# A change to a kernel

A Trainium2 kernel in Tile. Each change is traced through the code before it is run; then its result is given, and at the end why.

## The inputs

From the reference program:

~~~python
D_MODEL = 2048
BATCH = 1
SEQ = 256
DEPTH = 1
N_MIXERS = 2
HEAD_DIM = 128
GDN_QK_HEADS = D_MODEL // HEAD_DIM
GDN_V_HEADS = 2 * GDN_QK_HEADS
GDN_CONV = 4
GDN_CHUNK = 64
GDN_DQK = GDN_QK_HEADS * HEAD_DIM
GDN_DV = GDN_V_HEADS * HEAD_DIM
GDN_CONV_CH = 2 * GDN_DQK + GDN_DV
GDN_IN = GDN_CONV_CH + GDN_DV + 2 * GDN_V_HEADS
NSA_Q_HEADS = D_MODEL // HEAD_DIM
NSA_KV_HEADS = NSA_Q_HEADS // 4
NSA_GROUP = NSA_Q_HEADS // NSA_KV_HEADS
N_BRANCH = 3
CMP_LEN = 32
CMP_STRIDE = 16
SLC_LEN = 64
SLC_TOP = 16
WINDOW = 512
NSA_QBLOCK = 64
NSA_DQ = NSA_Q_HEADS * HEAD_DIM
NSA_DKV = NSA_KV_HEADS * HEAD_DIM
NSA_IN = NSA_DQ + 6 * NSA_DKV + NSA_Q_HEADS * N_BRANCH
_FF_RAW = -(-8 * D_MODEL // 3)
D_FF = -(-_FF_RAW // 256) * 256
ROPE_THETA = 10000.0
POS_OFFSET_MAX = 32768
LN_EPS = 1e-5
NORM_EPS = 1e-6
ALPHA_DN = (2 * DEPTH) ** 0.25
BETA_DN = (8 * DEPTH) ** -0.25
kernel_name = 'hybrid_gdn_nsa_deepnorm_adaln'
~~~

The reference program's inputs, by name, type and shape:

~~~text
x: float32 [1, 256, 2048]
c: float32 [1, 2048]
positions: int32 [1, 256]
mod_w: float32 [1, 2048, 12288]
mod_b: float32 [1, 12288]
ln_g: float32 [1, 2, 2048]
ln_b: float32 [1, 2, 2048]
ffn_w_gu: float32 [1, 2048, 11264]
ffn_w_down: float32 [1, 5632, 2048]
gdn_w_in: float32 [1, 2048, 12352]
gdn_conv_w: float32 [1, 4, 8192]
gdn_a_log: float32 [1, 32]
gdn_dt_bias: float32 [1, 32]
gdn_norm_w: float32 [1, 128]
gdn_w_out: float32 [1, 4096, 2048]
nsa_w_in: float32 [0, 2048, 5168]
nsa_cmp_pe: float32 [0, 2, 32, 128]
nsa_cmp_w1: float32 [0, 2, 4096, 128]
nsa_cmp_w2: float32 [0, 2, 128, 128]
nsa_w_out: float32 [0, 2048, 2048]
~~~

## The kernel

This version passes the check below.

~~~python
from contextlib import ExitStack, contextmanager
from heapq import heappop, heappush
import concourse.bass as bass
import concourse.tile as tile
from concourse import mybir
from concourse._compat import with_exitstack
F32 = mybir.dt.float32
F32R = mybir.dt.float32r
I32 = mybir.dt.int32
AF = mybir.ActivationFunctionType
OP = mybir.AluOpType
PSUM = bass.MemoryType.PSUM
DRAM = bass.MemoryType.DRAM
D = 2048
S = 256
KT = D // 128
FF = 5632
FT = FF // 128
NQ = 4
ALPHA = 2.0 ** 0.25
LN_EPS = 1e-5
NORM_EPS = 1e-6
QSCALE = 128.0 ** -0.5
@with_exitstack
def gdn_layer_kernel(ctx: ExitStack, tc: tile.TileContext, x, c, mod_w, mod_b, ln_g, ln_b,
                     w_gu, w_down, w_in, conv_w, a_log, dt_bias, norm_w, w_out, out):
    nc = tc.nc
    SPLIT, MOD0, MODEVERY = 10, 30.0, 0.95
    MGAP, CGAP0, CGAP, CSTEP = 1.5, 1.0, 2.0, 2.3
    CONV, PAIR, SILU = 0.2, 0.4, 2.4
    GDN, LAGAP, LA1, LA2, LA3, SOLVE, HOP = 3.0, 0.5, 0.3, 0.6, 1.5, 5.4, 0.6
    ALONE, MACW, ZW, OW = 1.5, 1.0, 0.1, 0.3
    consts = ctx.enter_context(tc.tile_pool(name="consts", bufs=1))
    work = ctx.enter_context(tc.tile_pool(name="work", bufs=2))
    stream = ctx.enter_context(tc.tile_pool(name="stream", bufs=1))
    held = ctx.enter_context(tc.tile_pool(name="held", bufs=1))
    psum = ctx.enter_context(tc.tile_pool(name="psum", bufs=1, space=PSUM))
    dram = ctx.enter_context(tc.tile_pool(name="dram", bufs=2, space=DRAM))
    act = nc.scalar.activation
    tt = nc.vector.tensor_tensor
    ts = nc.vector.tensor_scalar
    stt = nc.vector.scalar_tensor_tensor
    mm = nc.tensor.matmul
    tr = nc.tensor.transpose
    @contextmanager
    def at(p):
        old = tc.cur_priority
        tc.cur_priority = int((p + 200) * 1000)
        yield
        tc.cur_priority = old
    tasks = []
    now = [0.0]
    def spawn(t, gen):
        heappush(tasks, (t, len(seq), gen))
        seq.append(gen)
    seq = []
    def drain(but=None):
        while any(x_[2] is not but for x_ in tasks):
            advance(now[0] + 0.1)
    def advance(t):
        now[0] = t
        while tasks and tasks[0][0] <= t:
            t0, i, gen = heappop(tasks)
            with at(t0):
                d = next(gen, None)
            if d is not None:
                heappush(tasks, (t0 + d, i, gen))
    def pj():
        return psum.tile([128, 512], F32, name="pj", tag="pj", bufs=4)
    def tp():
        return psum.tile([128, 512], F32, name="tp", tag="tp", bufs=2)
    def gd():
        return psum.tile([128, 512], F32, name="gd", tag="gd", bufs=2)
    def f32(t):
        return t.bitcast(F32)
    x2 = x.rearrange("b s d -> (b s) d")
    out2 = out.rearrange("b s d -> (b s) d")
    mod_w2 = mod_w.rearrange("l k n -> (l k) n")
    w_in2 = w_in.rearrange("l k n -> (l k) n")
    w_out2 = w_out.rearrange("l k n -> (l k) n")
    w_gu2 = w_gu.rearrange("l k n -> (l k) n")
    w_down2 = w_down.rearrange("l k n -> (l k) n")
    crow = work.tile([16, 128], F32, name="crow", tag="rows", bufs=2)
    nc.sync.dma_start(crow, c.rearrange("b (k p) -> (b k) p", p=128))
    brow = work.tile([128, 128], F32, name="brow", tag="rows", bufs=2)
    nc.sync.dma_start(brow[:96], mod_b.rearrange("l (j p) -> (l j) p", p=128))
    jp = work.tile([128, 128], I32, name="jp", tag="hf", bufs=2)
    nc.gpsimd.iota(jp, pattern=[[1, 128]], base=0, channel_multiplier=-1)
    ident = consts.tile([128, 128], F32, name="ident")
    ts(ident, jp, 0.0, None, op0=OP.is_equal)
    upper = consts.tile([128, 128], F32, name="upper")
    ts(upper, jp, 0.0, None, op0=OP.is_ge)
    ones = upper[:, 127:128]
    mhalf = consts.tile([128, 16], F32, name="mhalf")
    nc.vector.memset(mhalf, -0.5)
    below = consts.tile([128, 128], F32, name="below")
    ts(below, jp, 0.0, -1e30, op0=OP.is_gt, op1=OP.mult)
    pbit = work.tile([128, 1], I32, name="pbit", tag="gw0", bufs=1)
    nc.gpsimd.iota(pbit, pattern=[[0, 1]], base=0, channel_multiplier=1)
    ts(pbit, pbit, 4, 1, op0=OP.logical_shift_right, op1=OP.bitwise_and)
    parity = consts.tile([128, 2], F32, name="parity")
    nc.vector.tensor_copy(parity[:, 1:2], pbit)
    ts(parity[:, 0:1], parity[:, 1:2], -1.0, 1.0, op0=OP.mult, op1=OP.add)
    csil = crow
    act(csil, crow, AF.Silu)
    p = tp()
    tr(p[:, :16], csil, ident[:16, :16])
    cond = consts.tile([128, 16], F32, name="cond")
    nc.vector.tensor_copy(cond, p[:, :16])
    def columns(src, n, name):
        o = consts.tile([128, n], F32, name=name)
        def steps():
            r = work.tile([128, 128], F32, name="prow", tag="rows", bufs=2)
            nc.gpsimd.dma_start(r[:n], src)
            yield 1.5
            p = tp()
            tr(p[:, :n], r[:n], ident[:n, :n])
            nc.vector.tensor_copy(o, p[:, :n])
        return o, steps()
    p = tp()
    tr(p[:, :96], brow[:96], ident[:96, :96])
    modb = consts.tile([128, 96], F32, name="modb")
    nc.vector.tensor_copy(modb, p[:, :96])
    conv_rows = conv_w.rearrange("l t (j p) -> (l t j) p", p=128)
    cw0, cw0_ = columns(conv_rows[0:128, :], 128, "cw0")
    cw1, cw1_ = columns(conv_rows[128:256, :], 128, "cw1")
    cw = [cw0, cw1]
    lng, lng_ = columns(ln_g.rearrange("l t (j p) -> (l t j) p", p=128), 32, "lng")
    lnb, lnb_ = columns(ln_b.rearrange("l t (j p) -> (l t j) p", p=128), 32, "lnb")
    nwc, nwc_ = columns(norm_w, 1, "nwc")
    alogB = consts.tile([128, 32], F32, name="alogB")
    dtB = consts.tile([128, 32], F32, name="dtB")
    def gate_rows():
        nc.gpsimd.dma_start(alogB, a_log.to_broadcast([128, 32]))
        nc.gpsimd.dma_start(dtB, dt_bias.to_broadcast([128, 32]))
        return
        yield
    for t, gen in ((1.0, cw0_), (2.0, cw1_), (4.0, gate_rows()), (16.0, lng_), (18.0, lnb_), (20.0, nwc_)):
        spawn(t, gen)
    xt = [held.tile([128, D], F32, name=f"x{t}", tag=f"o{t}") for t in range(2)]
    pos = [0]
    def wsrc(w, k0, nk, c0, ncol):
        return w[k0 * 128:(k0 + nk) * 128, c0:c0 + ncol].rearrange("(k p) c -> p k c", p=128)
    def load_split(src, shape, n, lead=None):
        a, b = shape
        raw = stream.tile([128, a * b], F32, name="raw", tag="raw", bufs=4)
        with at(n - SPLIT if lead is None else lead):
            nc.sync.dma_start(raw.rearrange("p (a b) -> p a b", a=a), src)
            hi = stream.tile([128, a * b], F32R, name="wh", tag="wh", bufs=4)
            lo = stream.tile([128, a * b], F32R, name="wl", tag="wl", bufs=4)
            act(hi, raw, AF.Copy)
            tt(lo, raw, f32(hi), op=OP.subtract)
        return hi, lo
    class Group:
        def __init__(self, w, c0, hi, lo, nk, done, alloc=pj):
            self.w, self.c0, self.hi, self.lo, self.nk, self.done, self.alloc = w, c0, hi, lo, nk, done, alloc
            self.ps = None
        def chunk(self, k0, lead=None, nk=4, outer=False):
            if self.ps is None:
                self.ps = [self.alloc(), self.alloc()]
            n = pos[0]
            w = [load_split(wsrc(self.w, k0 + 2 * i, 2, self.c0, 512), (2, 512), n + i / 2, lead)
                 for i in range(nk // 2)]
            order = [(kl, t) for kl in range(nk) for t in range(2)]
            if outer or k0 + nk == self.nk:
                order = [(kl, t) for t in range(2) for kl in range(nk)]
            for i, (kl, t) in enumerate(order):
                advance(n + i / 8)
                with at(n + i / 8):
                    k = k0 + kl
                    self.product(self.ps[t], k, t, kl, w, k == 0, k == self.nk - 1)
                    if k == self.nk - 1:
                        self.done(t, self.ps[t])
            pos[0] += nk / 4
        def product(self, ps, k, t, kl, w, start, stop):
            wh, wl = (a[:, (kl % 2) * 512:(kl % 2 + 1) * 512] for a in w[kl // 2])
            sh, sl = self.hi(k, t), self.lo(k, t)
            mm(ps, sh, wh, start=start, stop=False)
            mm(ps, sh, wl, start=False, stop=False)
            mm(ps, sl, wh, start=False, stop=stop)
        def run(self, last=4, first=4):
            self.chunk(0, nk=first, outer=first > 4)
            for k0 in range(first, self.nk - last, 4):
                self.chunk(k0)
            self.chunk(self.nk - last, nk=last)
    class PartGroup(Group):
        def __init__(self, *args, tiles):
            super().__init__(*args)
            self.tiles = tiles
        def chunk(self, k0, lead=None, nk=4):
            n = pos[0]
            ps = [self.alloc(), self.alloc()]
            w = [load_split(wsrc(self.w, k0 + 2 * i, 2, self.c0, 512), (2, 512), n + i / 2, lead)
                 for i in range(nk // 2)]
            for t in range(2):
                for kl in range(nk):
                    i = t * nk + kl
                    advance(n + i * nk / 32)
                    with at(n + i * nk / 32):
                        self.product(ps[t], k0 + kl, t, kl, w, kl == 0, kl == nk - 1)
                with at(n + (t + 1) * nk / 8):
                    if k0 == 0:
                        self.nat = getattr(self, "nat", []) + [self.tiles[t]()]
                        act(self.nat[t], ps[t], AF.Copy)
                    else:
                        tt(self.nat[t], ps[t], self.nat[t], op=OP.add)
                    if k0 + nk == self.nk:
                        self.done(t, None, self.nat[t])
            pos[0] += nk / 4
    sc1 = consts.tile([128, KT], F32, name="sc1")
    sh1 = consts.tile([128, KT], F32, name="sh1")
    sc2 = consts.tile([128, KT], F32, name="sc2")
    sh2 = consts.tile([128, KT], F32, name="sh2")
    ga1 = consts.tile([128, KT], F32, name="ga1")
    ga2 = consts.tile([128, KT], F32, name="ga2")
    def mac(acc, w, k):
        if k == 0:
            return ts(acc, w, cond[:, 0:1], None, op0=OP.mult)
        return stt(acc, w, cond[:, k:k + 1], acc, op0=OP.mult, op1=OP.add)
    def to_columns(p, hw, nb):
        acc = work.tile([128, 256], F32, name="sums", tag="hf", bufs=2)
        act(acc[:, 0:hw], p[:, 0:hw], AF.Copy)
        q = tp()
        for i in range(nb):
            mm(q[:, 4 * i:4 * i + 4], acc[:, i * 128:(i + 1) * 128], ident[:, 0:128:32], start=True, stop=True)
        return q[:, 0:4 * nb].rearrange("p (i j) -> p j i", j=4)
    mod_pairs = mod_w2.rearrange("(k p) (s c) -> p k s c", p=128, c=D)
    def mods_first(k0, nk, tags, t0, gap, by_dve):
        cols, hw = nk * 128, nk * 64
        per = 1024 // cols
        p = tp()
        rest = None
        for u in range(KT // per):
            pool, tag, n = tags[u % len(tags)]
            raw = pool.tile([128, per, 2 * cols], F32, name="mraw0", tag=tag, bufs=n)
            with at(t0 + gap * u):
                for kl in range(per):
                    nc.sync.dma_start(raw[:, kl].rearrange("p (s c) -> p s c", s=2),
                                      mod_pairs[:, per * u + kl, 0:2, k0 * 128:(k0 + nk) * 128])
            with at(t0 + gap * (u + 0.5)):
                for kl in range(per):
                    k = per * u + kl
                    if u in by_dve:
                        if rest is None:
                            rest = work.tile([128, 1024], F32, name="macc", tag="macc", bufs=1)
                            ts(rest[:, 0:2 * cols], raw[:, kl], cond[:, k:k + 1], None, op0=OP.mult)
                        else:
                            stt(rest[:, 0:2 * cols], raw[:, kl], cond[:, k:k + 1], rest[:, 0:2 * cols],
                                op0=OP.mult, op1=OP.add)
                        continue
                    for j in range(4):
                        mm(p[32 * j:32 * j + 32, 0:hw], cond[:, k:k + 1].to_broadcast([128, 32]),
                           raw[:, kl, j * hw:(j + 1) * hw], start=(k == 0), stop=(k == KT - 1))
                if rest is not None and u == max(by_dve) + 1:
                    for j in range(4):
                        mm(p[32 * j:32 * j + 32, 0:hw], ones.to_broadcast([128, 32]),
                           rest[:, j * hw:(j + 1) * hw], start=False, stop=False)
        with at(t0 + gap * (KT // per)):
            qv = to_columns(p, hw, nk // 2)
            def halves(a):
                return a[:, k0:k0 + nk].rearrange("p (h i) -> p h i", h=2)
            stt(halves(sc1), qv[:, 2:4], 1.0, halves(modb[:, 16:32]), op0=OP.add, op1=OP.add)
            tt(halves(sh1), qv[:, 0:2], halves(modb[:, 0:16]), op=OP.add)
    def mods_late(dst, j0, plus, every, pin=False):
        def load(i):
            raw = stream.tile([128, 1024], F32, name="mraw", tag="mraw", bufs=2)
            half, k = divmod(i, KT)
            c0 = j0 * 128 + half * 1024
            nc.sync.dma_start(raw, mod_w2[k * 128:(k + 1) * 128, c0:c0 + 1024])
            return raw
        ahead = [load(0)]
        for i in range(2 * KT):
            half, k = divmod(i, KT)
            if i + 1 < 2 * KT:
                ahead.append(load(i + 1))
            if k == 0:
                acc = work.tile([128, 1024], F32, name="macc", tag="macc", bufs=1)
            yield every / 2
            ins = mac(acc, ahead.pop(0), k)
            if pin and i == 0:
                tc.keep_in_program_order(ins)
            yield every / 2
            if k == KT - 1:
                yield MACW
                p = tp()
                for j in range(4):
                    mm(p[32 * j:32 * j + 32, 0:256], ones.to_broadcast([128, 32]), acc[:, j * 256:(j + 1) * 256],
                       start=True, stop=True)
                qv = to_columns(p, 256, 2)
                j = half * 8
                stt(dst[:, j:j + 8].rearrange("p (j i) -> p j i", j=4), qv, plus,
                    modb[:, j0 + j:j0 + j + 8].rearrange("p (j i) -> p j i", j=4), op0=OP.add, op1=OP.add)
    def h_tiles(tags, names):
        r = {}
        for part in range(2):
            for half in range(2):
                r[part, half] = held.tile([128, 8, 256], F32R, name=f"{names}{part}{half}",
                                          tag=tags[2 * part + half])
        return r
    hT = h_tiles(["h0", "h1", "h2", "h3"], "hT")
    def h_hi(k, t):
        return hT[0, k // 8][:, k % 8, t * 128:(t + 1) * 128]
    def h_lo(k, t):
        return hT[1, k // 8][:, k % 8, t * 128:(t + 1) * 128]
    def affine_split(src, dst, k, scale, shift):
        p = tp()
        for kk in range(2):
            for t in range(2):
                tr(p[:, kk * 256 + t * 128:kk * 256 + (t + 1) * 128],
                   src[t][:, (k + kk) * 128:(k + kk + 1) * 128], ident)
        hh = dst[0, k // 8][:, k % 8:k % 8 + 2, :].rearrange("p a b -> p (a b)")
        hl = dst[1, k // 8][:, k % 8:k % 8 + 2, :].rearrange("p a b -> p (a b)")
        hf = work.tile([128, 512], F32, name="hf", tag="hf", bufs=2)
        for kk in range(2):
            sl = slice(kk * 256, (kk + 1) * 256)
            act(hh[:, sl], p[:, sl], AF.Identity, scale=scale[:, k + kk:k + kk + 1], bias=shift[:, k + kk:k + kk + 1])
        for kk in range(2):
            sl = slice(kk * 256, (kk + 1) * 256)
            ts(hf[:, sl], p[:, sl], scale[:, k + kk:k + kk + 1], shift[:, k + kk:k + kk + 1], op0=OP.mult, op1=OP.add)
        tt(hl, hf, f32(hh), op=OP.subtract)
    gp_ctx = tc.tile_pool(name="gdn", bufs=1)
    gp = gp_ctx.__enter__()
    def tap(i, ct):
        half, o = divmod(i, 2)
        return cw[half][:, o * 64 + ct:o * 64 + ct + 1]
    beta = consts.tile([128, 2, 32], F32, name="beta")
    gc = consts.tile([128, 2, 32], F32, name="gc")
    ngc = consts.tile([128, 2, 32], F32, name="ngc")
    egc = consts.tile([128, 32], F32, name="egc")
    negc = consts.tile([128, 32], F32, name="negc")
    XN = gp.tile([64, 16, 64], F32, name="XN", tag="XN", bufs=1)
    nc.gpsimd.memset(XN[0:32, :, 32:64], 0.0)
    kse = consts.tile([128, 32], F32, name="kse")
    def gates(ps):
        bT = work.tile([128, 256], F32, name="bT", tag="hf", bufs=2)
        act(bT[64:128, :], ps[64:128, 0:256], AF.Copy)
        p = tp()
        for t in range(2):
            tr(p[:, t * 64:(t + 1) * 64], bT[64:128, t * 128:(t + 1) * 128], ident[64:128, 64:128])
        ba = work.tile([128, 2, 64], F32, name="ba", tag="hf", bufs=2)
        nc.vector.tensor_copy(ba, p[:, 0:128].rearrange("p (a b) -> p a b", a=2))
        nA = work.tile([128, 32], F32, name="nA", tag="gw0", bufs=1)
        act(nA, alogB, AF.Exp)
        e = work.tile([128, 2, 32], F32, name="e", tag="gw1", bufs=1)
        act(e, ba[:, :, 0:32], AF.Exp, scale=-1.0)
        ts(e, e, 1.0, None, op0=OP.add)
        nc.vector.reciprocal(beta, e)
        xa = work.tile([128, 2, 32], F32, name="xa", tag="gw2", bufs=1)
        tt(xa, ba[:, :, 32:64], dtB[:, None, :].to_broadcast([128, 2, 32]), op=OP.add)
        ab = work.tile([128, 2, 32], F32, name="ab", tag="gw3", bufs=1)
        stt(ab, xa, -1.0, xa, op0=OP.mult, op1=OP.max)
        en = work.tile([128, 2, 32], F32, name="en", tag="gw1", bufs=1)
        act(en, ab, AF.Exp, scale=-1.0)
        s = work.tile([128, 2, 32], F32, name="s", tag="gw3", bufs=1)
        ts(s, en, 2.0, None, op0=OP.add)
        nc.vector.reciprocal(s, s)
        tt(s, s, en, op=OP.mult)
        s2 = work.tile([128, 2, 32], F32, name="s2", tag="gw1", bufs=1)
        tt(s2, s, s, op=OP.mult)
        q = work.tile([128, 2, 32], F32, name="q", tag="gw4", bufs=1)
        ts(q, s2, 1.0 / 15.0, None, op0=OP.mult)
        for n in (13, 11, 9, 7, 5, 3):
            stt(q, q, 1.0 / n, s2, op0=OP.add, op1=OP.mult)
        stt(q, q, 1.0, s, op0=OP.add, op1=OP.mult)
        ts(xa, xa, 0.0, None, op0=OP.max)
        stt(q, q, 2.0, xa, op0=OP.mult, op1=OP.add)
        stt(q, q, -1.0, nA[:, None, :].to_broadcast([128, 2, 32]), op0=OP.mult, op1=OP.mult)
        p = tp()
        mm(p[:, 0:64], upper, q.rearrange("p a b -> p (a b)"), start=True, stop=True)
        mm(p[:, 64:96], ones.to_broadcast([128, 128]), q[:, 0, :], start=True, stop=True)
        nc.vector.tensor_copy(gc, p[:, 0:64].rearrange("p (a b) -> p a b", a=2))
        ts(ngc, gc, -1.0, None, op0=OP.mult)
        act(egc, gc[:, 1, :], AF.Exp)
        ts(negc, egc, -1.0, None, op0=OP.mult)
        tt(kse, p[:, 64:96], gc[:, 0, :], op=OP.subtract)
        act(kse, kse, AF.Exp)
    kq, knat, rk2, rq2, ik2 = {}, {}, {}, {}, {}
    oq, fo, LA, omq, state_done, state_ends = {}, {}, {}, {}, {}, set()
    def conv_silu(nat, h, ct, dst):
        p = tp()
        for i in range(2):
            for t in range(2):
                tr(p[:, i * 256 + t * 128:i * 256 + (t + 1) * 128], nat[t][:, (h + i) * 128:(h + i + 1) * 128], ident)
        y = gp.tile([128, 512], F32, name="cy", tag="cy", bufs=3)
        for i in range(2):
            o = i * 256
            act(y[:, o:o + 256], p[:, o:o + 256], AF.Copy, scale=tap(3, ct + i))
        for s in (1, 2, 3):
            for i in range(2):
                o = i * 256
                stt(y[:, o + s:o + 256], p[:, o:o + 256 - s], tap(3 - s, ct + i), y[:, o + s:o + 256],
                    op0=OP.mult, op1=OP.add)
        yv = y.rearrange("p (a b) -> p a b", a=2)
        act(yv if dst is None else dst, yv, AF.Silu)
        yield SILU
        return yv
    def evac(t, ps):
        n = gp.tile([128, 512], F32, name="nat", tag="nat", bufs=4)
        act(n, ps, AF.Copy)
        return n
    def qk_pair(q, which, nat, h, ss, both):
        ct0 = (16 if which == 0 else 0) + q * 4
        while q > 1 and q - 2 not in state_ends:
            yield 0.2
        if q not in kq:
            kq[q] = gp.tile([128, 4, 2, 256], F32, name="kq", tag="kq", bufs=2)
        if which == 0 and q not in knat:
            knat[q] = gp.tile([128, 4, 128], F32, name="knat", tag="knat", bufs=2)
        yield from conv_silu(nat, h, ct0 + h, kq[q][:, h:h + 2, which, :])
        p = tp()
        for c in range(2):
            for i in range(2):
                tr(p[:, c * 256 + i * 128:c * 256 + (i + 1) * 128],
                   kq[q][:, h + i, which, c * 128:(c + 1) * 128], ident)
        if which == 0:
            act(knat[q][:, h:h + 2, :], p[:, 0:256].rearrange("p (a b) -> p a b", a=2), AF.Copy)
        for c in range(2):
            for i in range(2):
                src = p[:, c * 256 + i * 128:c * 256 + (i + 1) * 128]
                act(src, src, AF.Square, accum_out=ss[:, c, h + i:h + i + 1])
        both.append(h)
    def qk_norm(q, which, ss, both):
        while len(both) < 2:
            yield 0.2
        ts(ss, ss, NORM_EPS, None, op0=OP.add)
        r = work.tile([128, 2, 4], F32, name="rn", tag=f"rn{which}", bufs=2)
        nc.gpsimd.tensor_tensor(r.rearrange("p a b -> p (a b)"), ss.rearrange("p a b -> p (a b)"),
                                mhalf[:, 0:8], op=OP.pow)
        r2 = work.tile([128, 2, 4, 2], F32, name="rr", tag=f"rr{which}", bufs=2)
        ts(r2, r[:, :, :, None].to_broadcast([128, 2, 4, 2]), 1.0 if which == 0 else QSCALE, None, op0=OP.mult)
        (rk2 if which == 0 else rq2)[q] = r2.rearrange("p a b c -> p a (b c)")
        if which == 0:
            i2 = work.tile([128, 2, 4, 2], F32, name="ik", tag="ik", bufs=2)
            tt(i2, r2, ss[:, :, :, None].to_broadcast([128, 2, 4, 2]), op=OP.mult)
            ik2[q] = i2.rearrange("p a b c -> p a (b c)")
        return
        yield
    def v_pair(q, half, nat, h):
        ct0 = 32 + q * 8 + half * 4
        vT = yield from conv_silu(nat, h, ct0 + h, None)
        while q not in ik2:
            yield 0.2
        p = tp()
        for c in range(2):
            for i in range(2):
                tr(p[:, c * 256 + i * 128:c * 256 + (i + 1) * 128], vT[:, i, c * 128:(c + 1) * 128], ident)
        hq = half * 4 + h
        for c in range(2):
            for i in range(2):
                act(oq[q][:, c, hq + i, :], p[:, c * 256 + i * 128:c * 256 + (i + 1) * 128], AF.Copy,
                    scale=ik2[q][:, c, hq + i:hq + i + 1])
    def la_task(q, c, g, sc):
        kqq, hv, la = kq[q], q * 8, LA[q]
        s0 = c * 8 + g * 4
        dg = gp.tile([128, 4, 128], F32, name="dg", tag="V", bufs=3)
        for i in range(4):
            h = hv + g * 4 + i
            act(dg[:, i, :], below, AF.Identity, bias=gc[:, c, h:h + 1])
        yield LA1
        pb = gd()
        for i in range(4):
            tr(pb[:, i * 128:(i + 1) * 128], dg[:, i, :], ident)
        dm = gp.tile([128, 4, 128], F32, name="dm", tag="V", bufs=3)
        for i in range(4):
            h = hv + g * 4 + i
            act(dm[:, i, :], pb[:, i * 128:(i + 1) * 128], AF.Exp, bias=ngc[:, c, h:h + 1])
        yield LA2
        pk = gd()
        for n in range(2):
            nn = g * 2 + n
            mm(pk[:, n * 256:(n + 1) * 256], kqq[:, nn, 0, c * 128:(c + 1) * 128],
               kqq[:, nn, :, c * 128:(c + 1) * 128], start=True, stop=True)
        for i in range(4):
            h = g * 4 + i
            src = pk[:, (i // 2) * 256:(i // 2 + 1) * 256].rearrange("p (a b) -> p a b", a=2)
            stt(la[:, s0 + i], src, sc[:, 0, c, h:h + 1], dm[:, i, None, :].to_broadcast([128, 2, 128]),
                op0=OP.mult, op1=OP.mult)
    def solve_task(q):
        la = LA[q]
        diag = gp.tile([128, 16, 32], F32, name="diag", tag="diag", bufs=1)
        for b in range(4):
            sl = slice(32 * b, 32 * b + 32)
            act(diag[sl], la[sl, :, 0, sl], AF.Copy)
        LD = gp.tile([128, 32, 32], F32, name="LD", tag="LD", bufs=1)
        nc.vector.transpose(LD.rearrange("p i (d s) -> p i d s", d=2),
                            diag.rearrange("p s i -> p i s")[:, :, None, :].to_broadcast([128, 32, 2, 16]))
        X = gp.tile([128, 32, 16], F32, name="X", tag="X", bufs=1)
        nc.gpsimd.memset(X, 0.0)
        for d in range(2):
            nc.gpsimd.tensor_copy(X.rearrange("p i c -> p (i c)")[:, 16 * d:512:33],
                                  parity[:, d:d + 1].to_broadcast([128, 16]))
        for j in range(31):
            n, m = 31 - j, j // 2 + 1
            tmp = gp.tile([128, 136], F32, name="tmp", tag="tmp", bufs=1)
            tv = tmp[:, 0:n * m].rearrange("p (a b) -> p a b", a=n)
            tt(tv, LD[:, j + 1:32, j:j + 1].to_broadcast([128, n, m]),
               X[:, j, None, 0:m].to_broadcast([128, n, m]), op=OP.mult)
            tt(X[:, j + 1:32, 0:m], X[:, j + 1:32, 0:m], tv, op=OP.subtract)
        XD = gp.tile([128, 16, 32], F32, name="XD", tag="diag", bufs=1)
        nc.vector.transpose(XD.rearrange("p s (c d) -> p c d s", d=2), X.rearrange("p i c -> p c i"))
        XT = gp.tile([128, 16, 32], F32, name="XT", tag="X", bufs=1)
        nc.vector.transpose(XT, XD)
        for b in range(4):
            sl = slice(32 * b, 32 * b + 32)
            act(la[sl, :, 0, sl], XT[sl], AF.Copy)
        for b in range(2):
            sl = slice(32 * b, 32 * b + 32)
            act(XN[sl, :, sl], XD[sl], AF.Copy)
        yield SOLVE + (ALONE if q == NQ - 1 else 0.0)
        ppv = gd().rearrange("p (s c) -> p s c", s=16)
        for s in range(16):
            mm(ppv[32:64, s, :], la[0:32, s, 0, 32:64], XD[0:32, s, :], start=True, stop=True)
            mm(ppv[96:128, s, :], la[64:96, s, 0, 96:128], XD[64:96, s, :], start=True, stop=True)
        nP = gp.tile([128, 16, 32], F32, name="nP", tag="X", bufs=1)
        act(nP[32:64], ppv[32:64], AF.Copy, scale=-1.0)
        act(nP[96:128], ppv[96:128], AF.Copy, scale=-1.0)
        yield HOP
        pxv = gd().rearrange("p (s c) -> p s c", s=16)
        for s in range(16):
            mm(pxv[32:64, s, :], la[32:64, s, 0, 32:64], nP[32:64, s, :], start=True, stop=True)
            mm(pxv[0:32, s, :], nP[32:64, s, :], la[32:64, s, 0, 32:64], start=True, stop=True)
            mm(pxv[64:96, s, :], nP[96:128, s, :], la[96:128, s, 0, 96:128], start=True, stop=True)
        act(XN[32:64, :, 0:32], pxv[32:64], AF.Copy)
        act(la[0:32, :, 0, 32:64], pxv[0:32], AF.Copy)
        act(la[64:96, :, 0, 96:128], pxv[64:96], AF.Copy)
        yield HOP
        nP6 = gp.tile([128, 16, 64], F32, name="nP6", tag="LD", bufs=1)
        for hf in range(2):
            pv = gd().rearrange("p (s c) -> p s c", s=8)
            for i in range(8):
                s = hf * 8 + i
                mm(pv[64:128, i, :], la[0:64, s, 0, 64:128], XN[:, s, :], start=True, stop=True)
            act(nP6[64:128, hf * 8:hf * 8 + 8, :], pv[64:128], AF.Copy, scale=-1.0)
        yield HOP
        for hf in range(2):
            pv = gd().rearrange("p (s c) -> p s c", s=8)
            for i in range(8):
                s = hf * 8 + i
                mm(pv[0:64, i, :], nP6[64:128, s, :], la[64:128, s, 0, 64:128], start=True, stop=True)
            act(la[0:64, hf * 8:hf * 8 + 8, 0, 64:128], pv[0:64], AF.Copy)
        yield HOP
    def state_task(q, g, sc):
        la, kqq, o, hv, om = LA[q], kq[q], oq[q], q * 8, omq[q]
        g4 = slice(g * 4, g * 4 + 4)
        def four(p):
            return p.rearrange("p (a b) -> p a b", a=4)
        pv = gd()
        for i in range(4):
            mm(pv[:, i * 128:(i + 1) * 128], la[:, g * 4 + i, 0, :], o[:, 0, g * 4 + i, :], start=True, stop=True)
        V = gp.tile([128, 4, 128], F32, name="V", tag="V", bufs=3)
        Vs = gp.tile([128, 4, 128], F32, name="Vs", tag="V", bufs=3)
        tt(Vs, four(pv), sc[:, 1, 0, g4, None].to_broadcast([128, 4, 128]), op=OP.mult)
        act(V, four(pv), AF.Copy)
        yield HOP
        ps_ = gd()
        for n in range(2):
            mm(ps_[:, n * 256:(n + 1) * 256], knat[q][:, g * 2 + n, :],
               Vs[:, 2 * n:2 * n + 2, :].rearrange("p a b -> p (a b)"), start=True, stop=True)
        St = gp.tile([128, 4, 128], F32, name="St", tag="St", bufs=1)
        act(St, four(ps_), AF.Copy)
        po = gd()
        for i in range(4):
            mm(po[:, i * 128:(i + 1) * 128], la[:, g * 4 + i, 1, :], V[:, i, :], start=True, stop=True)
        act(o[:, 0, g4, :], four(po), AF.Copy)
        for i in range(4):
            act(po[:, i * 128:(i + 1) * 128], po[:, i * 128:(i + 1) * 128], AF.Square,
                accum_out=om[:, 0, g * 4 + i:g * 4 + i + 1])
        yield HOP
        pks = gd()
        for n in range(2):
            mm(pks[:, n * 256:(n + 1) * 256], kqq[:, g * 2 + n, 0, 128:256],
               St[:, 2 * n:2 * n + 2, :].rearrange("p a b -> p (a b)"), start=True, stop=True)
        for i in range(4):
            h = g * 4 + i
            stt(o[:, 1, h, :], pks[:, i * 128:(i + 1) * 128], negc[:, hv + h:hv + h + 1], o[:, 1, h, :],
                op0=OP.mult, op1=OP.add)
        pq = gd()
        for n in range(2):
            mm(pq[:, n * 256:(n + 1) * 256], kqq[:, g * 2 + n, 1, 128:256],
               St[:, 2 * n:2 * n + 2, :].rearrange("p a b -> p (a b)"), start=True, stop=True)
        Qs = gp.tile([128, 4, 128], F32, name="Qs", tag="V", bufs=3)
        for i in range(4):
            h = hv + g * 4 + i
            act(Qs[:, i, :], pq[:, i * 128:(i + 1) * 128], AF.Copy, scale=egc[:, h:h + 1])
        yield HOP / 2
        pv = gd()
        for i in range(4):
            mm(pv[:, i * 128:(i + 1) * 128], la[:, 8 + g * 4 + i, 0, :], o[:, 1, g * 4 + i, :], start=True, stop=True)
        V2 = gp.tile([128, 4, 128], F32, name="V2", tag="V", bufs=3)
        act(V2, four(pv), AF.Copy)
        yield HOP
        po = gd()
        for i in range(4):
            mm(po[:, i * 128:(i + 1) * 128], la[:, 8 + g * 4 + i, 1, :], V2[:, i, :], start=True, stop=True)
        tt(o[:, 1, g4, :], four(po), Qs, op=OP.add)
        for i in range(4):
            act(V2[:, i, :], o[:, 1, g * 4 + i, :], AF.Square, accum_out=om[:, 1, g * 4 + i:g * 4 + i + 1])
        state_done[q] = state_done.get(q, 0) + 1
    def gdn(q):
        while q not in rq2 or q and q - 1 not in state_ends:
            yield 0.2
        hv, rk, rq = q * 8, rk2[q], rq2[q]
        LA[q] = gp.tile([128, 16, 2, 128], F32, name="LA", tag="LA", bufs=1)
        sc = work.tile([128, 2, 2, 8], F32, name="gsc", tag="gsc", bufs=2)
        tt(sc[:, 0], rk, rk, op=OP.mult)
        tt(sc[:, 0], sc[:, 0], beta[:, :, hv:hv + 8], op=OP.mult)
        tt(sc[:, 1, 0], sc[:, 0, 0], kse[:, hv:hv + 8], op=OP.mult)
        for c in range(2):
            for g in range(2):
                spawn(now[0] + LAGAP * (2 * c + g), la_task(q, c, g, sc))
        yield 3 * LAGAP + LA3
        yield from solve_task(q)
        omq[q] = work.tile([128, 2, 8], F32, name="om", tag="om", bufs=2)
        spawn(now[0] + 0.3, state_task(q, 1, sc))
        yield from state_task(q, 0, sc)
        while state_done.get(q) != 2:
            yield 0.1
        state_ends.add(q)
        f = work.tile([128, 2, 8], F32, name=f"fo{q}", tag=f"fo{q}", bufs=1)
        t = work.tile([128, 2, 8], F32, name="ft", tag="ft", bufs=1)
        tt(t, rq, rq, op=OP.mult)
        tt(t, t, omq[q], op=OP.mult)
        ts(t, t, 1.0 / 128.0, NORM_EPS, op0=OP.mult, op1=OP.add)
        nc.gpsimd.tensor_tensor(f.rearrange("p a b -> p (a b)"), t.rearrange("p a b -> p (a b)"), mhalf, op=OP.pow)
        tt(f, f, rq, op=OP.mult)
        fo[q] = f
    conv_free = [0.0]
    def conv_start():
        t = max(now[0] + CONV, conv_free[0])
        conv_free[0] = t + CSTEP
        return t
    def qk_done(q, which):
        nat = []
        def done(t, ps, n=None):
            nat.append(evac(t, ps) if n is None else n)
            if t == 0:
                return
            both = []
            ss = work.tile([128, 2, 4], F32, name="ss", tag="ss", bufs=2)
            t1 = conv_start()
            for h in (0, 2):
                spawn(t1 + PAIR / 2 * h, qk_pair(q, which, nat, h, ss, both))
            spawn(t1 + PAIR + SILU + 0.6, qk_norm(q, which, ss, both))
        return done
    def v_done(q, half):
        nat = []
        def done(t, ps, n=None):
            nat.append(evac(t, ps) if n is None else n)
            if t == 0:
                return
            if q not in oq:
                oq[q] = held.tile([128, 2, 8, 128], F32, name=f"oq{q}", tag=f"o{q}")
            t1 = conv_start()
            for h in (0, 2):
                spawn(t1 + PAIR / 2 * h, v_pair(q, half, nat, h))
            if half == 1:
                spawn(t1 - CONV + GDN, gdn(q))
        return done
    def oT_places():
        for _ in range(2):
            a = gp.tile([128, 2, 2, 512], F32R, name="oTa", tag="kq", bufs=2)
            for i in range(2):
                yield a[:, i, 0], a[:, i, 1]
        a = gp.tile([128, 4, 2, 512], F32R, name="oTb", tag="LA", bufs=1)
        for i in range(4):
            yield a[:, i, 0], a[:, i, 1]
        for tags in ((("knat", 2), ("knat", 2)), (("V", 3), ("V", 3)), (("X", 1), ("diag", 1)), (("V", 3), ("St", 1)),
                     (("cy", 3), ("cy", 3)), (("nat", 4), ("nat", 4)), (("nat", 4), ("nat", 4))):
            yield tuple(gp.tile([128, 512], F32R, name="oTc", tag=t, bufs=n) for t, n in tags)
        a = gp.tile([128, 2, 512], F32R, name="oTd", tag="LD", bufs=1)
        yield a[:, 0], a[:, 1]
    oT = {}
    places = oT_places()
    def o_task(k2):
        p = tp()
        for i in range(2):
            q, h = divmod(2 * k2 + i, 8)
            for t in range(2):
                tr(p[:, i * 256 + t * 128:i * 256 + (t + 1) * 128], oq[q][:, t, h, :], ident)
        oT[k2] = tuple(a.rearrange("p (a b) -> p a b", a=2) for a in next(places))
        split_into(*oT[k2], p, nwc)
    z_count = {}
    def z_done(q, half):
        def apply(t, n):
            while q not in fo:
                yield 0.5
            for i in range(4):
                h = half * 4 + i
                stt(oq[q][:, t, h, :], oq[q][:, t, h, :], fo[q][:, t, h:h + 1],
                    n[:, i * 128:(i + 1) * 128], op0=OP.mult, op1=OP.mult)
            if t == 1:
                for i in range(2):
                    while len(oT) < q * 4 + half * 2 + i or len(fo) < NQ:
                        yield 0.3
                    yield OW
                    o_task(q * 4 + half * 2 + i)
        def done(t, ps):
            n = gp.tile([128, 512], F32, name="nat", tag="nat", bufs=4)
            act(n, ps, AF.Silu)
            spawn(now[0] + ZW, apply(t, n))
        return done
    def split_into(hi, lo, src, scale=None):
        sv = src.rearrange("p (a b) -> p a b", a=2)
        if scale is None:
            act(hi, sv, AF.Copy)
            tt(lo, sv, f32(hi), op=OP.subtract)
        else:
            act(hi, sv, AF.Copy, scale=scale)
            stt(lo, sv, scale, f32(hi), op0=OP.mult, op1=OP.subtract)
    def pair_of(store):
        def hi(k, t):
            return store[k // 2][0][:, k % 2, t * 128:(t + 1) * 128]
        def lo(k, t):
            return store[k // 2][1][:, k % 2, t * 128:(t + 1) * 128]
        return hi, lo
    def pair_tiles(pool, tag):
        return tuple(pool.tile([128, 2, 256], F32R, name=f"{tag}{p}", tag=f"{tag}{p}") for p in "hl")
    def gate_row(tag, cols, name):
        row = held.tile([128, D], F32, name=name, tag=tag)
        for g in range(4):
            p = tp()
            for i in range(4):
                k = 4 * g + i
                tr(p[:, i * 128:(i + 1) * 128], cols[:, k:k + 1].to_broadcast([128, 128]), ident)
            act(row[:, g * 512:(g + 1) * 512], p, AF.Copy)
        return row
    def residual(row, g, t, ps, xin, st):
        sl = slice(g * 512, (g + 1) * 512)
        y = work.tile([128, 512], F32, name="ry", tag="hf", bufs=2)
        tt(y, ps, row[:, sl], op=OP.mult)
        stt(xin[t][:, sl], xin[t][:, sl], ALPHA, y, op0=OP.mult, op1=OP.add)
        nc.vector.bn_stats(st[t][:, g, :], xin[t][:, sl])
    def stat_tiles():
        return [work.tile([128, 4, 6], F32, name=f"st{t}", tag=f"st{t}", bufs=1) for t in range(2)]
    def norm_scalars(st, t):
        mv = work.tile([128, 2], F32, name="mv", tag="mv", bufs=2)
        nc.vector.bn_aggr(mv, st[t])
        rs = work.tile([128, 4], F32, name="rs", tag="rs", bufs=2)
        ts(rs[:, 0:1], mv[:, 1:2], LN_EPS, None, op0=OP.add)
        nc.gpsimd.tensor_tensor(rs[:, 1:2], rs[:, 0:1], mhalf[:, 0:1], op=OP.pow)
        stt(rs[:, 2:3], mv[:, 0:1], -1.0, rs[:, 1:2], op0=OP.mult, op1=OP.mult)
        return mv[:, 0:1], rs[:, 1:2], rs[:, 2:3]
    early = [(held, "o2", 1), (held, "o3", 1), (gp, "kq", 2), (gp, "kq", 2), (gp, "LA", 1)]
    def spare(*tags):
        return [lambda tag=tag, n=n: gp.tile([128, 512], F32, name="part", tag=tag, bufs=n) for tag, n in tags]
    def spare2(tag, n):
        both = []
        def half(t):
            if t == 0:
                both.append(gp.tile([128, 2, 512], F32, name="part", tag=tag, bufs=n))
            return both[-1][:, t]
        return [lambda: half(0), lambda: half(1)]
    first = (Group(w_in2, 2048, h_hi, h_lo, KT, qk_done(0, 0)),
             Group(w_in2, 0, h_hi, h_lo, KT, qk_done(0, 1)),
             PartGroup(w_in2, 4096, h_hi, h_lo, KT, v_done(0, 0), gd, tiles=spare(("V", 3), ("V", 3))),
             PartGroup(w_in2, 4608, h_hi, h_lo, KT, v_done(0, 1), gd, tiles=spare(("V", 3), ("X", 1))),
             PartGroup(w_in2, 2560, h_hi, h_lo, KT, qk_done(1, 0), gd, tiles=spare(("diag", 1), ("St", 1))),
             PartGroup(w_in2, 512, h_hi, h_lo, KT, qk_done(1, 1), gd, tiles=spare2("LD", 1)))
    t0 = -100.0
    for k0 in range(0, KT, 4):
        mods_first(k0, 4, early, t0, MGAP, (1, 3, 5) if k0 else ())
        with at(t0 + 8.2 * MGAP):
            for t in range(2):
                nc.sync.dma_start(xt[t][:, k0 * 128:(k0 + 4) * 128],
                                  x2[t * 128:(t + 1) * 128, k0 * 128:(k0 + 4) * 128])
        with at(t0 + 8.2 * MGAP + 0.5):
            for k in range(k0, k0 + 4, 2):
                affine_split(xt, hT, k, sc1, sh1)
        t0 += 8.5 * MGAP
        for i, group in enumerate(first):
            group.chunk(k0, t0 + CGAP0 + CGAP * i)
    n = pos[0]
    ba_w = [load_split(wsrc(w_in2, 8 * i, 8, 12224, 128), (8, 128), n - 1 + i / 2) for i in range(2)]
    with at(n - 4):
        pp = gd()[:, 0:256]
        for k in range(KT):
            wh, wl = (a[:, (k % 8) * 128:(k % 8 + 1) * 128] for a in ba_w[k // 8])
            hh, hl = hT[0, k // 8][:, k % 8, :], hT[1, k // 8][:, k % 8, :]
            mm(pp, wh, hh, start=(k == 0), stop=False)
            mm(pp, wl, hh, start=False, stop=False)
            mm(pp, wh, hl, start=False, stop=(k == KT - 1))
        gates(pp)
    def late_mods():
        yield from mods_late(ga1, 32, 1.0, MODEVERY)
        yield from mods_late(sc2, 64, 1.0, MODEVERY)
        yield from mods_late(sh2, 48, 0.0, MODEVERY)
        tt(A2, lng[:, 0:KT], sc2, op=OP.mult)
        tt(B2, lnb[:, 0:KT], sc2, op=OP.mult)
        tt(B2, B2, sh2, op=OP.add)
    A2 = consts.tile([128, KT], F32, name="A2")
    B2 = consts.tile([128, KT], F32, name="B2")
    mods_gen = late_mods()
    spawn(MOD0, mods_gen)
    def z_group(q, half):
        Group(w_in2, 8192 + q * 1024 + half * 512, h_hi, h_lo, KT, z_done(q, half)).run()
    for q in range(1, NQ):
        if q > 1:
            Group(w_in2, 2048 + q * 512, h_hi, h_lo, KT, qk_done(q, 0)).run()
            Group(w_in2, q * 512, h_hi, h_lo, KT, qk_done(q, 1)).run()
        for half in range(2):
            Group(w_in2, 4096 + q * 1024 + half * 512, h_hi, h_lo, KT, v_done(q, half)).run()
        if q == 1:
            z_group(0, 0)
    for z in range(1, 2 * NQ):
        z_group(z // 2, z % 2)
    z1 = pos[0]
    drain(mods_gen)
    with at(z1 - 2):
        r = [held.tile([128, D], F32, name=f"r{t}", tag=f"h{t}") for t in range(2)]
        for t in range(2):
            nc.gpsimd.dma_start(r[t], x2[t * 128:(t + 1) * 128, :])
        row1 = gate_row("h2", ga1, "ga1row")
        st1 = stat_tiles()
    def out_done(g):
        def done(t, ps):
            with at(now[0] - (40 if g == 3 else 0)):
                residual(row1, g, t, ps, r, st1)
        return done
    for g in range(4):
        Group(w_out2, g * 512, *pair_of(oT), 32, out_done(g)).run(8 if g == 3 else 4)
    gp_ctx.__exit__(None, None, None)
    drain()
    with at(pos[0] - 40):
        h2T = h_tiles(["o0", "o1", "o2", "o3"], "h2T")
        scalars = {}
    def ln1(t, k):
        _, rstd, shift = scalars[t]
        sl = slice(k * 128, (k + 4) * 128)
        act(r[t][:, sl], r[t][:, sl], AF.Identity, scale=rstd, bias=shift)
        p = tp()
        for i in range(4):
            tr(p[:, i * 128:(i + 1) * 128], r[t][:, (k + i) * 128:(k + i + 1) * 128], ident)
        hh = h2T[0, k // 8][:, k % 8:k % 8 + 4, t * 128:(t + 1) * 128]
        hl = h2T[1, k // 8][:, k % 8:k % 8 + 4, t * 128:(t + 1) * 128]
        hf = work.tile([128, 4, 128], F32, name="hf", tag="hf", bufs=2)
        for i in range(4):
            act(hh[:, i, :], p[:, i * 128:(i + 1) * 128], AF.Identity,
                scale=A2[:, k + i:k + i + 1], bias=B2[:, k + i:k + i + 1])
        for i in range(4):
            ts(hf[:, i, :], p[:, i * 128:(i + 1) * 128], A2[:, k + i:k + i + 1], B2[:, k + i:k + i + 1],
               op0=OP.mult, op1=OP.add)
        tt(hl, hf, f32(hh), op=OP.subtract)
    for t in range(2):
        with at(pos[0] - 40):
            scalars[t] = norm_scalars(st1, t)
    for t, k, ahead in ((0, 0, 30.1), (0, 4, 29.9), (0, 12, 29.9), (1, 0, 29.8), (1, 4, 29.5), (1, 8, 9.6), (0, 8, 8.0),
                        (1, 12, 7.5)):
        with at(pos[0] - ahead):
            ln1(t, k)
    def h2_hi(k, t):
        return h2T[0, k // 8][:, k % 8, t * 128:(t + 1) * 128]
    def h2_lo(k, t):
        return h2T[1, k // 8][:, k % 8, t * 128:(t + 1) * 128]
    NACT, NLATE = 13, 19
    st2 = stat_tiles()
    x1s = dram.tile([2, 128, D], F32, name="x1s", tag="x1s", bufs=1)
    aT, gates_ = {}, {}
    n0 = pos[0]
    with at(n0 + 16):
        for src, op in ((ln_g, OP.mult), (ln_b, OP.add)):
            row = held.tile([128, D], F32, name="lrow", tag="h2")
            nc.gpsimd.dma_start(row, src[:, 0, :].to_broadcast([128, D]))
            for t in range(2):
                for g in range(4):
                    sl = slice(g * 512, (g + 1) * 512)
                    tt(r[t][:, sl], r[t][:, sl], row[:, sl], op=op)
        for t in range(2):
            nc.gpsimd.dma_start(x1s[t], r[t])
    ht = [held.tile([128, 8, 256], F32R, name=f"ht{i}", tag=f"h{i}") for i in range(3)]
    late = {}
    for n in range(4):
        late[NACT + n] = (ht[0][:, 2 * n:2 * n + 2, :], ht[1][:, 2 * n:2 * n + 2, :])
    for n in range(2):
        late[NACT + 4 + n] = (ht[2][:, 2 * n:2 * n + 2, :], ht[2][:, 4 + 2 * n:6 + 2 * n, :])
    spawn(n0 + 20.0, mods_late(ga2, 80, 1.0, 2.0, True))
    with tc.tile_pool(name="ph3", bufs=1, reuse_waits="tile") as p3:
        def gate_done(j):
            def done(t, ps):
                gates_[j, t] = p3.tile([128, 512], F32, name="sg", tag="sg", bufs=2)
                act(gates_[j, t], ps, AF.Silu)
            return done
        nats = {}
        def up_done(j):
            def done(t, ps):
                nats[j, t] = p3.tile([128, 512], F32, name="an", tag="an", bufs=6)
                tt(nats[j, t], ps, gates_[j, t], op=OP.mult)
            return done
        def act_task(key):
            j, i2 = divmod(key, 2)
            p = tp()
            for i in range(2):
                for t in range(2):
                    tr(p[:, i * 256 + t * 128:i * 256 + (t + 1) * 128],
                       nats[j, t][:, (2 * i2 + i) * 128:(2 * i2 + i + 1) * 128], ident)
            aT[key] = late[key] if key >= NACT else pair_tiles(p3, f"aT{key}")
            split_into(*aT[key], p)
            return
            yield
        for j in range(11):
            Group(w_gu2, j * 512, h2_hi, h2_lo, KT, gate_done(j)).run(8 if j == 0 else 4, 8 if j == 0 else 4)
            Group(w_gu2, FF + j * 512, h2_hi, h2_lo, KT, up_done(j)).run()
            if j == 10:
                lt = [held.tile([128, 8, 256], F32R, name=f"lt{i}", tag=f"o{i}") for i in range(2)]
                for i in range(22 - NLATE):
                    late[NLATE + i] = (lt[0][:, 2 * i:2 * i + 2, :], lt[1][:, 2 * i:2 * i + 2, :])
            for key in (2 * j, 2 * j + 1):
                if key < NLATE:
                    spawn(pos[0] + 0.5 * (key % 2), act_task(key))
        drain()
        with at(pos[0]):
            for key in range(NLATE, 22):
                for _ in act_task(key):
                    pass
        row2 = gate_row("h3", ga2, "ga2row")
        r2 = [held.tile([128, D], F32, name=f"rr{t}", tag=f"o{2 + t}") for t in range(2)]
        for t in range(2):
            nc.gpsimd.dma_start(r2[t], x1s[t])
        lrow = {}
        def finish(t):
            with at(now[0] - 40):
                mean, rstd, shift = norm_scalars(st2, t)
            shares = ((0, 0, 512, True), (1, 0, 512, True), (2, 0, 512, False), (3, 0, 512, False)) if t == 0 else (
                (0, 0, 512, True), (1, 0, 512, True), (3, 0, 512, False), (2, 0, 256, True), (2, 256, 512, False))
            for g, c0, c1, by_dve in shares:
                ot = r2[t][:, g * 512 + c0:g * 512 + c1]
                gamma, bias = (lrow[i, g][:, c0:c1] for i in range(2))
                if by_dve:
                    stt(ot, ot, mean, gamma, op0=OP.subtract, op1=OP.mult)
                    stt(ot, ot, rstd, bias, op0=OP.mult, op1=OP.add)
                else:
                    act(ot, ot, AF.Identity, scale=rstd, bias=shift)
                    nc.gpsimd.tensor_tensor(ot, ot, gamma, op=OP.mult)
                    nc.gpsimd.tensor_tensor(ot, ot, bias, op=OP.add)
                nc.sync.dma_start(out2[t * 128:(t + 1) * 128, g * 512 + c0:g * 512 + c1], ot)
        def down_done(g):
            def done(t, ps):
                with at(now[0] - (40 if g == 3 else 0)):
                    residual(row2, g, t, ps, r2, st2)
                if g == 3:
                    finish(t)
            return done
        for g in range(4):
            if g == 1:
                for i, src in enumerate((ln_g, ln_b)):
                    for gg in range(4):
                        tag, n = ("sg", 2) if i and gg > 1 else ("an", 6)
                        lrow[i, gg] = p3.tile([128, 512], F32, name=f"l{i}{gg}", tag=tag, bufs=n)
                        nc.gpsimd.dma_start(lrow[i, gg], src[:, 1, gg * 512:(gg + 1) * 512].to_broadcast([128, 512]))
            Group(w_down2, g * 512, *pair_of(aT), FT, down_done(g)).run(8 if g == 3 else 4)
_INS = ['x', 'c', 'mod_w', 'mod_b', 'ln_g', 'ln_b', 'ffn_w_gu', 'ffn_w_down', 'gdn_w_in', 'gdn_conv_w',
        'gdn_a_log', 'gdn_dt_bias', 'gdn_norm_w', 'gdn_w_out']
_OUTS = [((1, S, D), 'float32')]
def kernel(**inputs):
    import numpy as _np
    import concourse.bacc as _bacc
    import concourse.tile as _tile
    from concourse import mybir as _mybir
    from concourse.bass_utils import run_bass_kernel_spmd as _run
    nc = _bacc.Bacc("TRN2", target_bir_lowering=False, num_devices=1)
    arrays, args = {}, []
    for name in _INS:
        a = _np.ascontiguousarray(inputs[name])
        arrays[f"in_{name}_dram"] = a
        args.append(nc.dram_tensor(f"in_{name}_dram", a.shape, _mybir.dt.from_np(a.dtype), kind="ExternalInput").ap())
    for i, (shape, dtype) in enumerate(_OUTS):
        dt = _mybir.dt.from_np(_np.dtype(dtype))
        args.append(nc.dram_tensor(f"out_{i}_dram", shape, dt, kind="ExternalOutput").ap())
    with _tile.TileContext(nc) as tc:
        gdn_layer_kernel(tc, *args)
    r = _run(nc, [arrays], core_ids=[0])
    got = tuple(r.results[0][f"out_{i}_dram"] for i in range(len(_OUTS)))
    return got[0]
~~~

## The check

Each version is built for the chip and then run in the instruction-level simulator with its race detector on. The run must end, and the outputs must be finite and agree with the reference within bounds. A version can fail by a data race, a semaphore race, a deadlock, NaN or inf, wrong values, a read of memory that it has not written, or a refusal by the build. The simulator fills memory that was never written with NaN and refuses most reads of bytes that still belong to an earlier tile. Tile gives a tile its slot at its first write; tiles of one tag take their slots in the order in which the code first writes them, while other ready work may be reordered; a deadlock over slots is found when the kernel is built.

## Change 1, to the kernel above

~~~diff
--- before.py
+++ after.py
@@ -28,7 +28,7 @@
     SPLIT, MOD0, MODEVERY = 10, 30.0, 0.95
     MGAP, CGAP0, CGAP, CSTEP = 1.5, 1.0, 2.0, 2.3
     CONV, PAIR, SILU = 0.2, 0.4, 2.4
-    GDN, LAGAP, LA1, LA2, LA3, SOLVE, HOP = 3.0, 0.5, 0.3, 0.6, 1.5, 5.4, 0.6
+    GDN, LAGAP, LA3, SOLVE, HOP = 3.0, 0.7, 1.5, 5.4, 0.6
     ALONE, MACW, ZW, OW = 1.5, 1.0, 0.1, 0.3
     consts = ctx.enter_context(tc.tile_pool(name="consts", bufs=1))
     work = ctx.enter_context(tc.tile_pool(name="work", bufs=2))
@@ -93,8 +93,6 @@
     ones = upper[:, 127:128]
     mhalf = consts.tile([128, 16], F32, name="mhalf")
     nc.vector.memset(mhalf, -0.5)
-    below = consts.tile([128, 128], F32, name="below")
-    ts(below, jp, 0.0, -1e30, op0=OP.is_gt, op1=OP.mult)
     pbit = work.tile([128, 1], I32, name="pbit", tag="gw0", bufs=1)
     nc.gpsimd.iota(pbit, pattern=[[0, 1]], base=0, channel_multiplier=1)
     ts(pbit, pbit, 4, 1, op0=OP.logical_shift_right, op1=OP.bitwise_and)
@@ -452,29 +450,28 @@
     def la_task(q, c, g, sc):
         kqq, hv, la = kq[q], q * 8, LA[q]
         s0 = c * 8 + g * 4
-        dg = gp.tile([128, 4, 128], F32, name="dg", tag="V", bufs=3)
+        pb = gd()
         for i in range(4):
             h = hv + g * 4 + i
-            act(dg[:, i, :], below, AF.Identity, bias=gc[:, c, h:h + 1])
-        yield LA1
-        pb = gd()
-        for i in range(4):
-            tr(pb[:, i * 128:(i + 1) * 128], dg[:, i, :], ident)
-        dm = gp.tile([128, 4, 128], F32, name="dm", tag="V", bufs=3)
-        for i in range(4):
-            h = hv + g * 4 + i
-            act(dm[:, i, :], pb[:, i * 128:(i + 1) * 128], AF.Exp, bias=ngc[:, c, h:h + 1])
-        yield LA2
+            tr(pb[:, i * 128:(i + 1) * 128], gc[:, c, h:h + 1].to_broadcast([128, 128]), ident)
         pk = gd()
         for n in range(2):
             nn = g * 2 + n
             mm(pk[:, n * 256:(n + 1) * 256], kqq[:, nn, 0, c * 128:(c + 1) * 128],
                kqq[:, nn, :, c * 128:(c + 1) * 128], start=True, stop=True)
+        dm = gp.tile([128, 4, 128], F32, name="dm", tag="V", bufs=3)
+        for i in range(4):
+            h = hv + g * 4 + i
+            act(dm[:, i, :], pb[:, i * 128:(i + 1) * 128], AF.Exp, bias=ngc[:, c, h:h + 1])
+        nc.gpsimd.affine_select(dm, dm, pattern=[[0, 4], [1, 128]], compare_op=OP.is_ge, fill=0.0,
+                                base=0, channel_multiplier=-1)
         for i in range(4):
             h = g * 4 + i
             src = pk[:, (i // 2) * 256:(i // 2 + 1) * 256].rearrange("p (a b) -> p a b", a=2)
             stt(la[:, s0 + i], src, sc[:, 0, c, h:h + 1], dm[:, i, None, :].to_broadcast([128, 2, 128]),
                 op0=OP.mult, op1=OP.mult)
+        return
+        yield
     def solve_task(q):
         la = LA[q]
         diag = gp.tile([128, 16, 32], F32, name="diag", tag="diag", bufs=1)
~~~

### Trace

**Step 1. The diff, hunk by hunk.**
- Constants: `LA1` and `LA2` go; `LAGAP` goes from 0.5 to 0.7.
- `below`, a [128,128] constant made from `jp`, goes: 512 bytes per partition less.
- `la_task`: `dg` (tag `V`) goes. `pb` (tag `gd`, one bank) is now filled by transposes of a broadcast column of `gc`. `pk` (tag `gd`) is written before `dm` (tag `V`). A new `nc.gpsimd.affine_select` works in place on `dm`.
- Both inner yields go; a `return` followed by a dead `yield` keeps the function a generator.

**Step 2. Are any removed names still used?** `LA1` and `LA2` occurred only in `yield LA1` and `yield LA2`, both removed. `LA3` remains in the tuple, which has five names and five values (3.0, 0.7, 1.5, 5.4, 0.6). `below` was read only by the removed `act(dg[:, i, :], below, ...)`. `jp` still feeds `ident` and `upper`. No NameError arises.

**Step 3. What does the transpose put in `pb`?** A transpose gives `in.T @ identity`. The input is in[p, m] = gc[p], a step-0 view of 128 columns, so pb[m, j] = gc[j] for every row m. Input, identity and output are all F32, and each transpose fills 128 columns of the 512 in one bank: i=0 columns 0..127, i=1 128..255, i=3 384..511. That is 2048 bytes, exactly one bank. `gate_row` has the same operand form, `cols[:, k:k + 1].to_broadcast([128, 128])`. Partitions come from dim 0 with a step of one row; the later step of 0 stays within the row. The operand is legal.

`transpose` takes no start flag here. Could four of them in one bank disturb each other? The Trainium skill's PSUM page says that four 128x128 transposes packed in one bank are fine, because nothing accumulates and clearing affects bits, not data. The regions are disjoint, so this closes.

**Step 4. Does the mask match the old one?** Formerly `jp` = j - p, so `below`[p, j] = -1e30 where j > p. After transposition, row p column j held gc[j] for j >= p and about -1e30 for j < p, and Exp with bias -gc[p] gave exp(gc[j]-gc[p]) or 0.

Now the Exp gives exp(gc[j]-gc[p]) everywhere. The select evaluates 0 + (-1)·p + 0·i + 1·j >= 0, that is j >= p, and keeps the value there, else 0.0. By hand:
- p=0: all 128 columns kept.
- p=64: columns 64..127 kept, 0..63 zeroed.
- p=127: only column 127 kept.
- The diagonal gives exp(0)=1 both ways.

The [0,4] dimension repeats this over the four heads and matches the shape [128,4,128]. Values agree with the old ones.

**Step 5. Can the discarded half overflow?** `q` ends as -exp(a_log)·softplus, so it is at most 0 and `gc` falls along the sequence. For j < p, gc[j]-gc[p] is positive and sums up to 127 decays. Exp exceeds F32 at about 88, so an average decay above roughly 0.7 per step would put inf in the lower half of `dm`. The old code never formed it, since -1e30 went in before Exp.

Where would such an inf go? `affine_select` is a selection with `fill=0.0`, not a product, so inf·0 is not formed. The only reader of the Exp result is that select. Then `stt` multiplies the selected `dm`, whose kept values are at most 1. Outputs therefore stay finite. Two things remain open: the distributions of `a_log` and `dt_bias` are not printed, and whether the simulator objects to an intermediate inf is not shown either. This is a residual risk for E, not a demonstrated failure.

**Step 6. Is the Pool operand legal?** GpSimd cannot touch PSUM. `dm` comes from `gp`, an SBUF pool; `pb` in PSUM is read by ScalarE only. Input and output are the same F32 access pattern, so element order is identical and nothing is read after being overwritten elsewhere.

**Step 7. Is the new chain ordered?** ScalarE writes `dm[:, i, :]` four times; Pool reads and writes all of `dm`; VectorE reads `dm[:, i, None, :]`. All three are accesses of a pool tile outside any critical section, so Tile generates the semaphores for write-to-read and read-to-write. The DVE therefore waits on Pool's completion, which covers all eight cores. Pool neighbours such as the `X` memset write other tiles. Even if the previous Pool instruction were the pow in `qk_norm`, the select reads nothing from it.

**Step 8. Slots in `gd` (two).** One trip holds `pb` and `pk`. First writes go `pb`, then `pk`. `pb` is freed by the four Exps, `pk` by the four `stt`. The next task's `pb` waits for this task's Exps, and its `pk` for this task's `stt` or for the Exps of that next `pb`, whichever frees a slot first. The Exps wait for a `V` slot. Can that slot depend on a later `gd` tile?

For q=0, the earlier holders of `V` are the three PartGroup `part` tiles, from `v_done(0,0)` (two) and `v_done(0,1)` (one). Their last readers are the transposes in `conv_silu`, which use `tp` and `cy`, not `gd`. Within the four tasks, `dm` number four waits for the `stt` of `dm` number one, whose inputs come earlier. No cycle. `V` demand drops from two tiles per task to one.

For q>0, `V` was last held by `Qs` and `V2` of the preceding `state_task`, all traced before `q - 1` enters `state_ends`.

**Step 9. Trace order around the scheduler.** The `LA` readers must be traced after all four `la_task` bodies. Tasks are spawned at now + 0, 0.7, 1.4, 2.1, and each now completes in its first `next`. `gdn` resumes 3·0.7+1.5 = 3.6 after its own task time. `now[0]` can run ahead of that time by one `advance` step, 1/8, so the last task starts at most at 2.225. It precedes 3.6 by a wide margin; formerly the last finished at 1.5+0.9 = 2.4 against 3.0. `solve_task` thus sees all 16 slots of `la`: s0 = 0, 4, 8, 12.

**Step 10. Is `gc` written before the first new read?** `gates(pp)` is traced directly after the `first` groups. After `v_done(0, 1)` two PartGroup chunks of one unit each follow, reaching at most two units later before `gates`. `gdn(0)` is spawned at t1 - 0.2 + 3.0, with t1 at least now + 0.2, hence at least 3.0 later. Its first `la_task` therefore reads a traced `gc`. `ngc` is written there too.

**Step 11. Later shift of 0.6 in `gdn`.** `solve_task` and `state_task` come later in position. Their consumers wait on conditions: `q - 1 not in state_ends`, `q not in fo`, `len(fo) < NQ`, `q - 2 not in state_ends`. `drain(mods_gen)` finishes all of them before the `oT` products. `oT_places` draws its tiles only once every `fo` exists. The order of `V`, `X` and `LD` requests thus stays consistent.

**Step 12. Weighing.** Mask, transpose and shapes agree, and slots form no cycle. The riskiest new access is the Exp of unmasked differences. Its inf, if any, is removed by `fill=0.0` in the select before `stt` reads `dm`. The forecast is a pass, with E as the main alternative.

Verdict before the run: it passes the check (chance of passing: 77 in 100).

### Result

The version produced NaN or inf.

~~~text
NonfiniteError: dt.float32@gd_2089_set+256:[[512, 128], [1, 128]]_acted has 595 nonfinite elements, 3.631591796875%
~~~

## Trying a fix

Step 5 of the trace found this overflow, but left its effect on the check open. The message places 595 nonfinite elements (3.63%) of a `[[512, 128], [1, 128]]` activation at `gd_2089_set+256`: the third head's Exp of `pb`, rejected before `affine_select` could discard them.

~~~diff
--- before.py
+++ after.py
@@ -463,7 +463,8 @@
         for i in range(4):
             h = hv + g * 4 + i
-            act(dm[:, i, :], pb[:, i * 128:(i + 1) * 128], AF.Exp, bias=ngc[:, c, h:h + 1])
-        nc.gpsimd.affine_select(dm, dm, pattern=[[0, 4], [1, 128]], compare_op=OP.is_ge, fill=0.0,
+            act(dm[:, i, :], pb[:, i * 128:(i + 1) * 128], AF.Identity, bias=ngc[:, c, h:h + 1])
+        nc.gpsimd.affine_select(dm, dm, pattern=[[0, 4], [1, 128]], compare_op=OP.is_ge, fill=-1e30,
                                 base=0, channel_multiplier=-1)
+        act(dm, dm, AF.Exp)
         for i in range(4):
             h = g * 4 + i
~~~

Identity forms only finite differences, the select puts -1e30 where j < p, and Exp then sees no positive argument beyond rounding, so it yields at most about 1, with zero in the masked half as in the original. No tile or byte is added. The new write order on `dm` is ScalarE, Pool, ScalarE, VectorE, which Tile orders. What remains is a race or wrong values that the early stop hid; the trace found neither, so a pass is likely. Chance of passing: 88 in 100.

The patched version passed the check.

The run passed: no activation result was nonfinite, the outputs agreed with the reference, and no race fault lay behind the first; the patched version was not run on a chip. The patch cures the fault, since the overflowing exponentials are no longer formed. It keeps the broadcast transposes, the `affine_select`, the removal of `dg` and `below` and the single-stage task, and adds only one more pass over `dm`. VectorE only reads `dm`, so the order given before the run is one of accesses, not of writes.

## Why change 1 failed

The rule is that an exponent must be bounded over every element the Exp computes, not only over those kept afterwards. It follows from float32's range and from the check, which lists "NaN or inf" as a failure.

Before the change `below` protected the Exp line: its -1e30 went into `dg`, so `pb` arrived with the half where j < p already masked.

On a chip (not run), `affine_select` with `fill=0.0` would likely replace each inf before `stt` reads `dm`, so probably only the checker objects.

The trace in hindsight. Step 5 found the exact place: "so an average decay above roughly 0.7 per step would put inf in the lower half of `dm`." It then left open "whether the simulator objects to an intermediate inf". The check as printed lists "NaN or inf" as a failure and does not limit it to the outputs, so this question deserved more weight. Step 12 repeated the error by letting the select excuse the Exp.

The size could have been weighed too. Softplus at 0 is about 0.69, and 127 such decays with exp(a_log) = 1 already sum to about 88. At the same softplus, a head with a larger `a_log` goes beyond that. The input distributions are not printed, but the removed `below`, which put -1e30 in ahead of Exp, showed that the passing code never formed these values.

Step 4 is right for the values after the select. It compares only the end results, not the intermediate that the check also inspects. The patched version passed with the slots and the task timing of steps 8 to 10 unchanged.

To carry over. When a change moves a causal mask from before an Exp to after it, bound the exponent over the discarded half as well. Under a check that rejects inf on the way, a later select does not excuse the overflow.
